# A change to a kernel

A Trainium2 kernel in Tile for eight cores. Each change is traced through the code before it is run; then its result is given, and at the end why.

## The inputs

From the reference program:

~~~python
D_MODEL = 1024
BATCH = 1
SEQ = 256
DEPTH = 1
DEC_BATCH = 1
DEC_SEQ = 2048
PAST_LEN = 128
CONV_WIDTH = D_MODEL // 2
CONV_GROUPS = 8
CONV_TAPS = 3
N_HEADS = 8
QK_NOPE_DIM = 64
QK_ROPE_DIM = 32
V_HEAD_DIM = 64
ATTN_WIDTH = N_HEADS * V_HEAD_DIM
Q_LORA_RANK = 384
KV_LORA_RANK = 256
MIX_WIDTH = CONV_WIDTH + ATTN_WIDTH
ROPE_THETA = 10000.0
Q_BLOCK = 128
NORM_EPS = 1e-6
SPLIT_SIZES = (CONV_WIDTH, CONV_WIDTH, CONV_WIDTH, CONV_WIDTH,
               Q_LORA_RANK, KV_LORA_RANK, QK_ROPE_DIM, ATTN_WIDTH)
IN_WIDTH = 4 * CONV_WIDTH + Q_LORA_RANK + KV_LORA_RANK + QK_ROPE_DIM + ATTN_WIDTH
kernel_name = "hymba_shortconv_mla_sandwich_encoder"
_drawn_inputs = setup_float32
def setup_float32(seed: int = 0) -> dict:
    key = jax.random.key(0)
    ks = jax.random.split(key, 12)
    f32 = jnp.float32
    nrm = lambda k, shp, scale: (jax.random.normal(k, shp, f32) * scale)
    return {
        "x_prompt": nrm(ks[0], (BATCH, SEQ, D_MODEL), 1.0),
        "x_sample": nrm(ks[1], (DEC_BATCH, DEC_SEQ, D_MODEL), 1.0),
        "norm_pre": 1.0 + nrm(ks[2], (DEPTH, D_MODEL), 0.02),
        "w_in": nrm(ks[3], (DEPTH, D_MODEL, IN_WIDTH), D_MODEL ** -0.5),
        "conv_w": nrm(ks[4], (DEPTH, CONV_TAPS, CONV_WIDTH), CONV_TAPS ** -0.5),
        "q_norm": 1.0 + nrm(ks[5], (DEPTH, Q_LORA_RANK), 0.02),
        "w_uq": nrm(ks[6], (DEPTH, Q_LORA_RANK, N_HEADS * (QK_NOPE_DIM + QK_ROPE_DIM)), Q_LORA_RANK ** -0.5),
        "kv_norm": 1.0 + nrm(ks[7], (DEPTH, KV_LORA_RANK), 0.02),
        "w_ukv": nrm(ks[8], (DEPTH, KV_LORA_RANK, N_HEADS * (QK_NOPE_DIM + V_HEAD_DIM)), KV_LORA_RANK ** -0.5),
        "w_out": nrm(ks[9], (DEPTH, MIX_WIDTH, D_MODEL), MIX_WIDTH ** -0.5),
        "norm_post": 1.0 + nrm(ks[10], (DEPTH, D_MODEL), 0.02),
    }
def setup_float32(seed=0):
    import zlib
    import numpy as np
    out = dict(_drawn_inputs(seed))
    spreads = {}
    factors = {'q_norm': 8.0, 'kv_norm': 8.0, 'norm_post': 4.123}
    for name, (base, spread) in spreads.items():
        noise = np.random.default_rng([zlib.crc32(name.encode()), seed]).standard_normal(out[name].shape)
        drawn = base * np.exp(spread * noise) if base else spread * noise
        out[name] = __import__('jax').numpy.asarray(drawn.astype(out[name].dtype))
    for name, factor in factors.items():
        out[name] = (out[name] * factor).astype(out[name].dtype)
    return out
def setup_inputs():
    return {k: jnp.asarray(v).astype(jnp.bfloat16) for k, v in setup_float32(0).items()}
~~~

## The kernel

This version passes the check below. Lines that stand in the diff are not repeated here, as marked.

~~~python
import math
import numpy as np
import concourse.bass as bass
import concourse.tile as tile
from concourse.libnrt import PhysicalAddress, get_dma_mask_from_physical, logical_to_physical_core_id
from concourse import mybir
F32 = mybir.dt.float32
F16 = mybir.dt.float16
BF = mybir.dt.bfloat16
AF = mybir.ActivationFunctionType
ALU = mybir.AluOpType
AX = mybir.AxisListType
ENG = mybir.EngineType
D = 1024
NT = 292
NK = 290
PO = 258
H = 8
EPS = 1e-6
GROUPS = [list(range(8))]
def input_shard_spec():
    return {}
def _tables():
    inv = 1.0 / (10000.0 ** (np.arange(0, 32, 2, dtype=np.float32) / 32.0))
    tab = np.ones((8, 128, 2 * NT + 1), np.float32)
    for r in range(8):
        pos = np.zeros(NT, np.float32)
        pos[1:257] = r * 256 + np.arange(256)
        pos[259:291] = r * 32 + np.arange(32)
        ang = (pos[None, :] * inv[:, None].astype(np.float32)).astype(np.float32)
        c, s = np.cos(ang), np.sin(ang)
        for j in range(4):
            tab[r, 32 * j : 32 * j + 32, 0:NT] = np.concatenate([c, c])
            tab[r, 32 * j : 32 * j + 32, NT : 2 * NT] = np.concatenate([-s, s])
        if r == 0:
            tab[r, 35, 2 * NT] = 0.0
            tab[r, 1, 2 * NT] = 0.0
        if r == 7:
            tab[r, 0, 2 * NT] = 0.0
            tab[r, 34, 2 * NT] = 0.0
    return tab
# ... lines 42 to 48 stand in the diff
        tc.psum_pool(name="ps", bufs=1) as ps,
        tc.manual_schedule(engines={ENG.PE, ENG.Activation, ENG.DVE, ENG.Pool, ENG.SP}),
    ):
        _body(tc, nc, ins, outs, tab_d, fold_d, cst, wk, ps)
def _body(tc, nc, ins, outs, tab_d, fold_d, cst, wk, ps):
    xs, xp = ins["x_sample"], ins["x_prompt"]
    w_in, w_uq, w_ukv, w_out = ins["w_in"], ins["w_uq"], ins["w_ukv"], ins["w_out"]
    y_p, y_s = outs
    state = {}
    def S():
        return ps.tile([128, 2, 512], F32, name="pS", tag="S", bufs=2)
    def Tt(dt=F32, shape=None):
# ... lines 61 to 70 stand in the diff
    ident_b = cst.tile([128, 128], BF, name="ident_b")
    warm = cst.tile([128, 512], BF, name="warm", tag="cv")
    ones256 = cst.tile([128, 128], BF, name="ones256")
    ones128 = cst.tile([128, 128], BF, name="ones128")
    lnc = cst.tile([128, 1], F32, name="lnc")
    def wtile(n, name):
        return cst.tile([128, 8, n], BF, name=name, tag=name)
    wkv, wql = wtile(288, "wkv"), wtile(384, "wql")
    wza, wzc, wu, wc, wb = (wtile(512, nm) for nm in ("wza", "wzc", "wu", "wc", "wb"))
    wukv = cst.tile([128, 2, 1024], BF, name="wukv", tag="wukv")
    wuq = cst.tile([128, 3, 768], BF, name="wuq", tag="wuq")
    wo = cst.tile([128, 8, D], BF, name="wo")
# ... lines 83 to 89 stand in the diff
    nc.gpsimd.dma_start(rows[11:13, :], ins["kv_norm"][0].rearrange("(k p) -> k p", p=128))
    nc.gpsimd.dma_start(rows[13:25, :], ins["conv_w"][0].rearrange("t (k p) -> (t k) p", p=128))
    pid = nc.partition_id([ENG.SP])
    pid_a = nc.partition_id([ENG.Activation])
# ... lines 94 to 111 stand in the diff
        nc.sync.dma_start(gpo[32 * j : 32 * j + 32, :], ins["norm_post"][0][js].partition_broadcast(32))
    nc.gpsimd.memset(ident[:], 0.0)
    nc.gpsimd.affine_select(
        out=ident[:], in_=ident[:], compare_op=ALU.not_equal, fill=1.0, base=0, pattern=[[-1, 128]], channel_multiplier=1
    )
    nc.vector.tensor_copy(ident_b[:], ident[:])
# ... lines 118 to 124 stand in the diff
    sqkv = cst.tile([128, 2, NT], BF, name="sqkv")
    wkp = cst.tile([128, 8, 128], BF, name="wkp", tag="wkp")
    wk_c = cst.tile([128, 2, 512], BF, name="wk_c")
    wqn = cst.tile([128, 3, 512], BF, name="wqn", tag="wqn")
# ... lines 129 to 135 stand in the diff
    nc.gpsimd.tensor_copy(wkp[:, :, 32:48], wkv[:, :, 272:288])
    nc.gpsimd.tensor_copy(wkp[:, :, 48:64], wkv[:, :, 256:272])
    for k in range(2):
        nc.gpsimd.tensor_copy(
            wk_c[:, k, :].rearrange("p (h d) -> p h d", d=64),
            wukv[:, k, :].rearrange("p (h e) -> p h e", e=128)[:, :, 0:64],
        )
    for k in range(3):
        src = wuq[:, k, :].rearrange("p (h e) -> p h e", e=96)
        pe = wqp[:, k, 0, :].rearrange("p (h e) -> p h e", e=32)
        sw = wqp[:, k, 1, :].rearrange("p (h e) -> p h e", e=32)
        nc.gpsimd.tensor_copy(pe, src[:, :, 64:96])
        nc.gpsimd.tensor_copy(sw[:, :, 0:16], src[:, :, 80:96])
        nc.gpsimd.tensor_copy(sw[:, :, 16:32], src[:, :, 64:80])
    for k in range(3):
        src = wuq[:, k, :].rearrange("p (h e) -> p h e", e=96)
        nc.gpsimd.tensor_copy(wqn[:, k, :].rearrange("p (h d) -> p h d", d=64), src[:, :, 0:64])
    pw = M(1)
    def spin(n):
        for _ in range(n):
            nc.tensor.matmul(pw[:], warm[:, 0:128], warm[:], start=True, stop=True)
    hT = cst.tile([128, 8, NT], F16, name="hT", tag="hT")
    scal = cst.tile([128, 25], F32, name="scal")
    sq_junk = cst.tile([128, D], BF, name="sq_junk")
    sq_junk2 = cst.tile([128, D], BF, name="sq_junk2", tag="gz")
    ss3 = [cst.tile([128, 1], F32, name=f"ssx{i}") for i in range(3)]
    ln3 = [cst.tile([128, 1], F32, name=f"lnx{i}") for i in range(3)]
    rs3 = [cst.tile([128, 1], F32, name=f"rsx{i}") for i in range(3)]
    dg3 = [cst.tile([128, 128], F16, name=f"dg{i}", tag=f"y{i}0") for i in range(3)]
    sizes = (128, 128, 36)
    def x_rstd(i):
        n = sizes[i]
        nc.scalar.activation(ln3[i][:n, :], ss3[i][:n, :], AF.Ln, scale=1.0 / D, bias=EPS)
        nc.scalar.activation(rs3[i][:n, :], ln3[i][:n, :], AF.Exp, scale=-0.5)
    def x_sq(i):
        n = sizes[i]
# ... lines 172 to 180 stand in the diff
        for k in range(8):
            nc.tensor.matmul(
                pt[:, k, 0:n], x_sb[i][:n, k * 128 : (k + 1) * 128], dg3[i][:n, :n], start=True, stop=True
            )
        return pt
# ... lines 186 to 191 stand in the diff
    nc.vector.scalar_tensor_tensor(
        sq_junk2[:], x_sb[1][:], 1.0, x_sb[1][:], ALU.mult, ALU.mult, accum_out=ss3[1][:]
    )
# ... lines 195 to 217 stand in the diff
    def proj2(w, jj):
        p = S()
        for e in range(2):
            proj(p[:, e, 0:NT], w, 2 * jj + e)
        return p
    rk = cst.tile([128, NT], F32, name="rk")
    mq = cst.tile([128, NT], F32, name="mq")
    latq = cst.tile([128, 3, NT], F16, name="latq")
    sqq = cst.tile([128, 3, NT], BF, name="sqq")
# ... lines 227 to 251 stand in the diff
    def k_up(jj):
        pk = S()
        for j2 in range(2):
# ... lines 255 to 267 stand in the diff
            nc.tensor.matmul(
                p[:, :], latkv[:, k, o : o + 128],
                wukv[:, k, :].rearrange("p (h e) -> p h e", e=128)[:, :, 64:128],
                start=(k == 0), stop=(k == 1),
            )
    k_up(0)
    k_up(1)
    KTa = cst.tile([97, 8, H, NK], F16, name="KTa")
    Va = cst.tile([128, 8, 2, H, 65], BF, name="Va")
    Vpa = cst.tile([128, 2, H, 65], BF, name="Vpa")
    gather = tc.collective(replica_groups=GROUPS, shared_outs=[KTa[:], Va[:], Vpa[:]], sems=2)
    cc = gather.__enter__()
    n = cc.remote_dma_broadcast_einops(
        KTa[:].rearrange("p r h t -> p r (h t)"), KT[:].rearrange("p h t -> p (h t)"),
        remote_sem=cc.sems[0], repeat="R p f -> S p R f",
    )
    wload(nc.gpsimd, wu, 0, 512)
    pqs.append(M(0)[:, 0:NT])
    proj(pqs[2], wql, 2)
    nc.scalar.activation(sqq[:, 2, :], pqs[2], AF.Square)
    pza = S()
    proj(pza[:, 0, 0:NT], wza, 0)
    pssq = M(1)
    for k in range(3):
        nc.tensor.matmul(pssq[:, 0:NT], ones128[:], sqq[:, k, :], start=(k == 0), stop=(k == 2))
    nc.scalar.activation(mq[:], pssq[:, 0:NT], AF.Ln, bias=3 * EPS)
    nc.scalar.activation(mq[:], mq[:], AF.Exp, scale=-0.5, bias=lnc[:, 0:1])
    for k in range(3):
        nc.vector.scalar_tensor_tensor(
            latq[:, k, :], pqs[k], scal[:, 8 + k : 9 + k], mq[:], ALU.mult, ALU.mult
        )
    proj(pza[:, 1, 0:NT], wza, 1)
    gz = cst.tile([128, 4, NT], BF, name="gz", tag="gz")
    gc = cst.tile([128, 4, NT], BF, name="gc")
    nc.scalar.activation(gz[:, 0:2, :], pza[:, :, 0:NT], AF.Silu)
    QT = cst.tile([97, H, NK], F16, name="QT")
    rab = cst.tile([128, 2, 2, NT], F16, name="rab", tag="rab")
    ra, rb = rab[:, 0], rab[:, 1]
    mixT = cst.tile([128, 8, NK], BF, name="mixT")
    tap = cst.tile([128, 3, NK], F32, name="tap", tag="wqp")
    cu = cst.tile([128, 4, NT], BF, name="cu", tag="wkp")
    cv = cst.tile([128, 4, NK], BF, name="cv", tag="cv")
    u_sb = cst.tile([128, 4, NT], BF, name="u_sb")
    def q_pe(e, dst, t0):
        p = S()
        for j in range(2):
            for k in range(3):
                nc.tensor.matmul(
                    p[:, j, 0:NT], wqp[:, k, e, j * 128 : j * 128 + 128], latq[:, k, :], start=(k == 0), stop=(k == 2)
                )
        nc.vector.tensor_tensor(
# ... lines 319 to 335 stand in the diff
    def conv_u(j):
        p = Tt()
        proj(p[:, 0:NT], wu, j)
        nc.scalar.activation(u_sb[:, j, :], p[:, 0:NT], AF.Copy)
    def conv_c(j):
        p = S()
        proj(p[:, 0, 0:NT], wc, j)
        wt = [scal[:, 13 + 4 * t + j : 14 + 4 * t + j] for t in range(3)]
        nc.vector.tensor_tensor(cu[:, j, :], p[:, 0, 0:NT], u_sb[:, j, :], ALU.mult)
        for t in range(3):
            nc.gpsimd.tensor_scalar_mul(tap[:, t, :], cu[:, j, t : t + NK], wt[t])
        nc.gpsimd.tensor_add(tap[:, 0, :], tap[:, 0, :], tap[:, 1, :])
        nc.gpsimd.tensor_add(tap[:, 0, :], tap[:, 0, :], tap[:, 2, :])
        nc.gpsimd.tensor_mul(cv[:, j, :], tap[:, 0, :], gc[:, j, 1 : 1 + NK])
    def conv_b(j):
        p = S()
        proj(p[:, 0, 0:NT], wb, j)
        nc.vector.tensor_tensor(mixT[:, j, :], p[:, 0, 1 : 1 + NK], cv[:, j, :], ALU.mult)
    gate(wza, gz, 1)
    q_pe(0, ra, 0)
    q_pe(1, rb, NT)
    for h in range(H):
        sl = slice(32 * (h % 4), 32 * (h % 4) + 32)
        (nc.vector if h < 4 else nc.gpsimd).tensor_tensor(
            QT[64:96, h, :], ra[sl, h // 4, 1 : 1 + NK], rb[sl, h // 4, 1 : 1 + NK], ALU.add
        )
    pv0, pv1, pv2 = M(0), M(1), Tt()
    v_up(0, pv0)
    v_up(1, pv1)
    v_up(2, pv2)
    nc.scalar.activation(V[:, 0, :, 0:64], pv0[:, :].rearrange("p (h d) -> p h d", d=64), AF.Copy)
    nc.scalar.activation(V[:, 1, :, 0:64], pv1[:, :].rearrange("p (h d) -> p h d", d=64), AF.Copy)
    nc.vector.tensor_copy(Vp[:, :, 0:64], pv2[0:32, :].rearrange("p (h d) -> p h d", d=64))
    m = cc.remote_dma_broadcast_einops(
        Va[:].rearrange("p r b h d -> p r (b h d)"), V[:].rearrange("p b h d -> p (b h d)"),
        remote_sem=cc.sems[1], repeat="R p f -> S p R f",
    )
    m += cc.remote_dma_broadcast_einops(
        Vpa[:].rearrange("p a h d -> p a (h d)"), Vp[:].rearrange("p h d -> p (h d)"),
        remote_sem=cc.sems[1], repeat="R (a p) f -> S (R p) a f", sizes={"a": 2},
    )
    wload(nc.gpsimd, wc, 1024, 1536)
    wload(nc.gpsimd, wb, 512, 1024)
    nc.gpsimd.dma_start(wo[:], w_out[0].rearrange("(k p) c -> p k c", p=128))
    nc.gpsimd.dma_start(gpost[:], ins["norm_post"][0].partition_broadcast(128))
    cc.wait_inc(cc.sems[0], n, acquire=[KTa[:]])
    cc.wait_inc(cc.sems[1], m, acquire=[Va[:], Vpa[:]])
    gather.__exit__(None, None, None)
    q_nope(0)
    q_nope(1)
# ... lines 386 to 394 stand in the diff
    PTs = [PTa[:, 0], PTa[:, 1], PTb[:]]
# ... lines 396 to 412 stand in the diff
        if c == 1:
            nm = wk.tile([128, 1], F16, name="nm", bufs=4)
# ... lines 415 to 462 stand in the diff
        nc.gpsimd.tensor_copy(
            KTp[:, a, :, :].rearrange("p h (r t) -> p h r t", t=16),
            KTa[:, :, :, PO + a * 16 : PO + a * 16 + 16].rearrange("p r h t -> p h r t"),
        )
    pst = {}
    def p_s():
        p = S()[:, 0]
        for h in range(H):
            nc.tensor.matmul(
                p[(h % 4) * 32 : (h % 4) * 32 + 32, (h // 4) * 256 : (h // 4) * 256 + 256],
                QT[0:96, h, PO : PO + 32], KTa[0:96, :, h, PO : PO + 32],
                start=True, stop=True, tile_position=(0, (h % 4) * 32), skip_group_check=True,
            )
        nm = cst.tile([128, 2], F16, name="nmp")
        nc.vector.tensor_reduce(nm[:], p.rearrange("p (g k) -> p g k", g=2), AX.X, ALU.max, negate=True)
        pst["nm"] = nm
    def p_row():
        pm = Tt()
        for g in range(2):
            nc.tensor.matmul(
                pm[:, g * 128 : g * 128 + 128], pst["nm"][:, g : g + 1].to_broadcast([128, 128]), ident[:],
                start=True, stop=True,
            )
        nc.scalar.activation(
            QT[96:97, :, PO : PO + 32], pm[96:97, 0:256].rearrange("p (h q) -> p h q", q=32), AF.Copy
        )
    def p_st():
        p = Tt()
        for a in range(2):
            for h in range(H):
                i = a * 8 + h
                nc.tensor.matmul(
                    p[:, i * 32 : i * 32 + 32], KTp[0:97, a, h, :],
                    QT[0:97, h, PO : PO + 32], start=True, stop=True,
                )
        ptp = cst.tile([128, 16, 32], BF, name="ptp")
        nc.scalar.activation(ptp[:], p[:].rearrange("p (k q) -> p k q", q=32), AF.Exp)
        pst["pt"] = ptp
    def p_pv():
        p = S()
        for h in range(H):
            for a in range(2):
                nc.tensor.matmul(
                    p[0:32, h // 4, (h % 4) * 65 : (h % 4) * 65 + 65], pst["pt"][:, a * 8 + h, :],
                    Vpa[:, a, h, :], start=(a == 0), stop=(a == 1),
                )
        rc = cst.tile([32, 2, 4], F32, name="rcp")
        ov = p[0:32, :, 0:260].rearrange("p g (h d) -> p g h d", d=65)
        nc.vector.reciprocal(rc[:], ov[:, :, :, 64])
        for g in range(2):
            nc.vector.tensor_tensor(
                att_p[:, g * 256 : g * 256 + 256].rearrange("p (h d) -> p h d", d=64),
                ov[:, g, :, 0:64], rc[:, g, :].unsqueeze(2).to_broadcast([32, 4, 64]), ALU.mult,
            )
    def p_t():
        pm = ps.tile([128, 4, 32], BF, name="pA", tag="S", bufs=2)
        for c in range(4):
            nc.tensor.transpose(pm[:, c, :], att_p[:, c * 128 : (c + 1) * 128], ident_b[0:32, 0:32])
# ... lines 521 to 560 stand in the diff
            for j in range(4):
                nc.tensor.matmul(
                    p[32 * j : 32 * j + 32, :], mixT[:, k, PO : PO + 32], wo[:, k, 256 * j : 256 * j + 256],
                    start=(k == 0), stop=(k == 7), tile_position=(0, 32 * j), skip_group_check=True,
                )
        ss = wk.tile([128, 1], F32, name="sso0")
        nc.scalar.activation(sq_junk[:, 0:256], p, AF.Square, accum_out=ss[:])
# ... lines 568 to 574 stand in the diff
        nc.scalar.activation(rstd[:], lnv[:], AF.Exp, scale=-0.5)
        t = yt[2][:, 0:256]
        nc.vector.scalar_tensor_tensor(t, pst["po"], rstd[:, 0:1], gpo[:], ALU.mult, ALU.mult)
        nc.vector.tensor_tensor(Y2[:], t, xpo[:], ALU.add)
    n = len(units)
    extra = {}
    for i, f in enumerate(
        [(conv_u, 2), (conv_c, 0), (conv_u, 3), (conv_c, 1), (conv_b, 0), (conv_c, 2), (conv_b, 1), (conv_c, 3),
         (conv_b, 2), None, (conv_b, 3)]
    ):
        if f:
# ... lines 586 to 593 stand in the diff
        if i + 1 < n and i % 4 != 1:
            row(i + 1)
        if i >= 1:
# ... lines 597 to 606 stand in the diff
        if i + 2 < n:
# ... lines 608 to 622 stand in the diff
    conv_u(0)
    s_pass(1, 0)
    conv_u(1)
    s_pass(1, 1)
# ... lines 627 to 647 stand in the diff
                logical_to_physical_core_id(arm.logical - rank + r, arm.node_id_4, trn_type="TRN2") for r in range(8)
            ]
            masks = [get_dma_mask_from_physical(p, phys[0]) for p in phys]
            if rank == 0:
                inc = sum(bin(m).count("1") for m in masks[1:])
# ... lines 653 to 663 stand in the diff
                            js, ps_ = slice(256 * j, 256 * j + 256), slice(32 * j, 32 * j + 32)
                            store(y_p[0, 0:32, js], Y2[ps_, :])
                            store(y_p[0, 32:256, js].rearrange("(r t) c -> t r c", t=32), Ya2[ps_, :, :])
            else:
# ... lines 668 to 675 stand in the diff
                        dst, src, remote_sem=cc2.sems[sem], pid=pa.pnc, routing_id=pa.rid, dma_engine_mask=masks[rank]
                    )
~~~

## The check

Each version is built for the chip and then run in the instruction-level simulator with its race detector on. The run must end, and the outputs must be finite and agree with the reference within bounds. A version can fail by a data race, a semaphore race, a deadlock, NaN or inf, wrong values, a read of memory that it has not written, or a refusal by the build. The simulator fills memory that was never written with NaN and refuses most reads of bytes that still belong to an earlier tile. Tile gives a tile its slot at its first write; tiles of one tag take their slots in the order in which the code first writes them, while other ready work may be reordered; a deadlock over slots is found when the kernel is built.

## Change 1, to the kernel above

~~~diff
--- before.py
+++ after.py
@@ -42,7 +42,8 @@
 def kernel(tc: tile.TileContext, ins: dict, outs: list) -> None:
     nc = tc.nc
     tab_d = nc.inline_tensor(_tables(), name="rope_tab")
-    fold_d = nc.inline_tensor(np.tile(np.eye(32, dtype=np.float32), (4, 4)), name="fold32")
+    fold_np = np.stack([np.tile(np.eye(32), (4, 4)), np.tile(np.eye(64), (2, 2))], axis=1).astype(np.float32)
+    fold_d = nc.inline_tensor(fold_np, name="fold")
     with (
         tc.sbuf_pool(name="cst", bufs=1) as cst,
         tc.sbuf_pool(name="wk", bufs=2) as wk,
@@ -61,10 +62,11 @@
         return ps.tile(shape or [128, 512], dt, name="pT", tag="T", bufs=2)
     def M(j, dt=F32, shape=None):
         return ps.tile(shape or [128, 512], dt, name=f"pM{j}", tag=f"M{j}")
-    x_sb = [cst.tile([128, D], BF, name=f"x{i}") for i in range(3)]
+    x_sb = [cst.tile([128, D], BF, name=f"x{i}", tag=f"x{i}") for i in range(3)]
     xpo = cst.tile([128, 256], BF, name="xpo")
     gpo = cst.tile([128, 256], BF, name="gpo")
-    fold = cst.tile([128, 128], F32, name="fold")
+    fold = cst.tile([128, 2, 128], F32, name="fold")
+    gpq = cst.tile([128, 512], BF, name="gpq")
     rows = cst.tile([25, 128], BF, name="rows")
     tab = cst.tile([128, 2 * NT + 1], F32, name="tab")
     ident = cst.tile([128, 128], F16, name="ident")
@@ -83,7 +85,9 @@
     gpost = cst.tile([128, D], BF, name="gpost")
     def wload(eng, t, c0, c1):
         eng.dma_start(t[:], w_in[0, :, c0:c1].rearrange("(k p) c -> p k c", p=128))
+    KT = cst.tile([97, H, NK], F16, name="KT")
     nc.vector.memset(warm[:], 0.0)
+    nc.vector.memset(KT[96:97, :, :], 1.0)
     nc.scalar.preload_act_table_set("natural_log_exp_and_others")
     nc.gpsimd.dma_start(rows[0:8, :], ins["norm_pre"][0].rearrange("(k p) -> k p", p=128))
     nc.gpsimd.dma_start(rows[8:11, :], ins["q_norm"][0].rearrange("(k p) -> k p", p=128))
@@ -94,18 +98,18 @@
     nc.sync.dma_start(x_sb[0][:], xs[0, bass.ds(pid * 256, 128), :])
     nc.scalar.dma_start(x_sb[1][:], xs[0, bass.ds(pid_a * 256 + 128, 128), :])
     nc.sync.dma_start(x_sb[2][2:34, :], xp[0, bass.ds(pid * 32, 32), :])
-    wload(nc.scalar, wkv, 2432, 2720)
-    nc.sync.dma_start(x_sb[2][0:1, :], xs[0, bass.ds((pid * 256 + 256) % 2048, 1), :])
-    nc.sync.dma_start(x_sb[2][35:36, :], xs[0, bass.ds((pid * 256 + 2047) % 2048, 1), :])
+    nc.scalar.dma_start(x_sb[2][0:1, :], xs[0, bass.ds((pid_a * 256 + 256) % 2048, 1), :])
     nc.sync.dma_start(x_sb[2][1:2, :], xp[0, bass.ds((pid * 32 + 255) % 256, 1), :])
+    nc.scalar.dma_start(x_sb[2][35:36, :], xs[0, bass.ds((pid_a * 256 + 2047) % 2048, 1), :])
     nc.sync.dma_start(x_sb[2][34:35, :], xp[0, bass.ds((pid * 32 + 32) % 256, 1), :])
+    wload(nc.sync, wkv, 2432, 2720)
     nc.sync.dma_start(tab[:], tab_d[bass.ds(pid, 1), :, :].rearrange("o p t -> (o p) t"))
     nc.sync.dma_start(wukv[:], w_ukv[0].rearrange("(k p) c -> p k c", p=128))
     wload(nc.sync, wql, 2048, 2432)
     nc.sync.dma_start(wuq[:], w_uq[0].rearrange("(k p) c -> p k c", p=128))
     wload(nc.sync, wza, 2720, 3232)
     wload(nc.sync, wzc, 1536, 2048)
-    nc.sync.dma_start(fold[:], fold_d[:, :])
+    nc.sync.dma_start(fold[:], fold_d[:, :, :])
     for j in range(4):
         js = slice(256 * j, 256 * j + 256)
         nc.sync.dma_start(xpo[32 * j : 32 * j + 32, :], xp[0, bass.ds(pid * 32, 32), js])
@@ -118,7 +122,6 @@
     nc.vector.memset(ones256[:], 1.0 / 256)
     nc.vector.memset(ones128[:], 1.0 / 128)
     nc.vector.memset(lnc[:], 0.5 * math.log(3.0) - 0.5 * math.log(96.0))
-    KT = cst.tile([97, H, NK], F16, name="KT")
     V = cst.tile([128, 2, H, 65], BF, name="V")
     Vp = cst.tile([32, H, 65], BF, name="Vp")
     latkv = cst.tile([128, 2, 388], F16, name="latkv")
@@ -129,7 +132,6 @@
     wqp = cst.tile([128, 3, 2, 256], BF, name="wqp", tag="wqp")
     nc.vector.memset(latkv[:, :, NT:388], 0.0)
     nc.gpsimd.memset(wkp[:, :, 64:128], 0.0)
-    nc.gpsimd.memset(KT[96:97, :, :], 1.0)
     nc.gpsimd.memset(V[:, :, :, 64:65], 1.0)
     nc.gpsimd.memset(Vp[:, :, 64:65], 1.0)
     nc.gpsimd.tensor_copy(wkp[:, :, 0:32], wkv[:, :, 256:288])
@@ -172,9 +174,8 @@
         nc.scalar.activation(sq_junk[:n, :], x_sb[i][:n, :], AF.Square, accum_out=ss3[i][:n, :])
     def x_diag(i):
         n = sizes[i]
-        if i == 2:
-            nc.vector.tensor_mul(rs3[i][:n, :], rs3[i][:n, :], tab[:n, 2 * NT : 2 * NT + 1])
-        nc.vector.tensor_scalar_mul(dg3[i][:n, :n], ident[:n, :n], rs3[i][:n, 0:1])
+        src = identm if i == 2 else ident
+        nc.scalar.activation(dg3[i][:n, :n], src[:n, :n], AF.Copy, scale=rs3[i][:n, 0:1])
     def x_t(i):
         n = sizes[i]
         pt = S()[:].rearrange("p a (b t) -> p (a b) t", t=128)
@@ -186,6 +187,7 @@
     def g_mul(dst, src, k0, k1):
         gb = scal[:, k0:k1].unsqueeze(2)
         nc.vector.tensor_tensor(dst, src, gb.to_broadcast(list(dst.shape)), ALU.mult)
+    identm = cst.tile([128, 36], F16, name="identm")
     spin(10)
     pr = M(0, BF, [128, 32])
     nc.tensor.transpose(pr[:, 0:25], rows[:, :], ident_b[0:25, 0:25])
@@ -195,23 +197,28 @@
     nc.vector.tensor_copy(scal[:], pr[:, 0:25])
     x_sq(0)
     x_rstd(0)
+    x_diag(0)
     x_rstd(1)
-    x_diag(0)
+    x_diag(1)
+    x_sq(2)
+    x_rstd(2)
     pt = x_t(0)
     spin(2)
-    x_diag(1)
-    g_mul(hT[:, :, 1:129], pt, 0, 8)
+    g_mul(hT[:, 0:4, 1:129], pt[:, 0:4, :], 0, 4)
+    g_mul(hT[:, 4:8, 1:129], pt[:, 4:8, :], 4, 8)
     pt = x_t(1)
     spin(3)
-    x_sq(2)
-    x_rstd(2)
+    g_mul(hT[:, 0:4, 129:257], pt[:, 0:4, :], 0, 4)
+    g_mul(hT[:, 4:8, 129:257], pt[:, 4:8, :], 4, 8)
+    xq2 = cst.tile([128, 2, 512], BF, name="xq2", tag="x1")
+    xq = [xq2[:, 0], xq2[:, 1]]
+    for e in range(2):
+        es, eq = slice(512 * e, 512 * e + 512), slice(64 * e, 64 * e + 64)
+        for j in range(2):
+            nc.sync.dma_start(xq[j][eq, :], xs[0, bass.ds(pid * 256 + 128 + 64 * j, 64), es])
+        nc.sync.dma_start(gpq[eq, :], ins["norm_post"][0][es].partition_broadcast(64))
+    nc.vector.tensor_scalar_mul(identm[0:36, :], ident[0:36, 0:36], tab[0:36, 2 * NT : 2 * NT + 1])
     x_diag(2)
-    g_mul(hT[:, 0:4, 129:257], pt[:, 0:4, :], 0, 4)
-    for k in range(4, 8):
-        nc.scalar.activation(hT[:, k, 129:257], pt[:, k, :], AF.Copy, scale=scal[:, k : k + 1])
-    pt = x_t(2)
-    g_mul(hT[:, :, 257:292], pt[:, :, 0:35], 0, 8)
-    g_mul(hT[:, :, 0:1], pt[:, :, 35:36], 0, 8)
     def proj(out, w, c):
         for k in range(8):
             nc.tensor.matmul(out, w[:, k, c * 128 : (c + 1) * 128], hT[:, k, :], start=(k == 0), stop=(k == 7))
@@ -227,25 +234,35 @@
     kr = cst.tile([32, 2, NT], F32, name="kr")
     kpe = cst.tile([32, NT], F16, name="kpe")
     pkv = S()
-    for k in range(2):
-        proj(pkv[:, k, 0:NT], wkv, k)
-    nc.scalar.activation(sqkv[:], pkv[:, :, 0:NT], AF.Square)
+    def proj_kv(c, t0, t1):
+        for k in range(8):
+            nc.tensor.matmul(
+                pkv[:, c, t0:t1], wkv[:, k, c * 128 : (c + 1) * 128], hT[:, k, t0:t1], start=(k == 0), stop=(k == 7)
+            )
+    proj_kv(0, 1, 257)
+    pt = x_t(2)
+    g_mul(hT[:, :, 257:292], pt[:, :, 0:35], 0, 8)
+    g_mul(hT[:, :, 0:1], pt[:, :, 35:36], 0, 8)
+    proj_kv(1, 1, 257)
+    proj_kv(0, 257, NT)
+    proj_kv(1, 257, NT)
+    nc.scalar.activation(sqkv[:, :, 1:NT], pkv[:, :, 1:NT], AF.Square)
     pkp = M(0)
     proj(pkp[:, 0:NT], wkp, 0)
     nc.vector.tensor_tensor(kr[:, 0, :], pkp[0:32, 0:NT], tab[0:32, 0:NT], ALU.mult)
     nc.vector.tensor_tensor(kr[:, 1, :], pkp[32:64, 0:NT], tab[32:64, NT : 2 * NT], ALU.mult)
     pss = M(1)
     for k in range(2):
-        nc.tensor.matmul(pss[:, 0:NT], ones256[:], sqkv[:, k, :], start=(k == 0), stop=(k == 1))
-    nc.scalar.activation(rk[:], pss[:, 0:NT], AF.Ln, bias=EPS)
-    nc.scalar.activation(rk[:], rk[:], AF.Exp, scale=-0.5)
+        nc.tensor.matmul(pss[:, 1:NT], ones256[:], sqkv[:, k, 1:NT], start=(k == 0), stop=(k == 1))
+    nc.scalar.activation(rk[:, 1:NT], pss[:, 1:NT], AF.Ln, bias=EPS)
+    nc.scalar.activation(rk[:, 1:NT], rk[:, 1:NT], AF.Exp, scale=-0.5)
     pqs = [Tt()[:, 0:NT], Tt()[:, 0:NT]]
     for k in range(2):
         proj(pqs[k], wql, k)
         nc.scalar.activation(sqq[:, k, :], pqs[k], AF.Square)
     for k in range(2):
         nc.vector.scalar_tensor_tensor(
-            latkv[:, k, 0:NT], pkv[:, k, 0:NT], scal[:, 11 + k : 12 + k], rk[:], ALU.mult, ALU.mult
+            latkv[:, k, 1:NT], pkv[:, k, 1:NT], scal[:, 11 + k : 12 + k], rk[:, 1:NT], ALU.mult, ALU.mult
         )
     nc.vector.tensor_tensor(kpe[:], kr[:, 0, :], kr[:, 1, :], ALU.add)
     nc.vector.tensor_copy(KT[64:96, :, :], kpe[:, 1 : 1 + NK].unsqueeze(1).to_broadcast([32, H, NK]))
@@ -255,13 +272,16 @@
             j = 2 * jj + j2
             for k in range(2):
                 nc.tensor.matmul(
-                    pk[:, j2, 0:NT], wk_c[:, k, j * 128 : (j + 1) * 128], latkv[:, k, 0:NT],
+                    pk[:, j2, 1:NT], wk_c[:, k, j * 128 : (j + 1) * 128], latkv[:, k, 1:NT],
                     start=(k == 0), stop=(k == 1),
                 )
-        for e in range(2):
-            sl = slice(64 * e, 64 * e + 64)
-            nc.vector.tensor_copy(KT[0:64, 4 * jj + e, :], pk[sl, 0, 1 : 1 + NK])
-            nc.scalar.activation(KT[0:64, 4 * jj + 2 + e, :], pk[sl, 1, 1 : 1 + NK], AF.Copy)
+        for j2 in range(2):
+            for e in range(2):
+                dst, src = KT[0:64, 4 * jj + 2 * j2 + e, :], pk[64 * e : 64 * e + 64, j2, 1 : 1 + NK]
+                if jj:
+                    nc.scalar.activation(dst, src, AF.Copy)
+                else:
+                    nc.vector.tensor_copy(dst, src)
     def v_up(j, p):
         o = (1, 129, 259)[j]
         for k in range(2):
@@ -319,17 +339,24 @@
             dst, p[:, :, 0:NT], tab[:, t0 : t0 + NT].unsqueeze(1).to_broadcast([128, 2, NT]), ALU.mult
         )
     def q_nope(jj):
-        p = S()
+        if jj:
+            pp = [Tt()[:], Tt()[:]]
+        else:
+            p = S()
+            pp = [p[:, 0], p[:, 1]]
         for j2 in range(2):
             j = 2 * jj + j2
             for k in range(3):
                 nc.tensor.matmul(
-                    p[:, j2, 0:NT], wqn[:, k, j * 128 : j * 128 + 128], latq[:, k, :], start=(k == 0), stop=(k == 2)
-                )
-        for e in range(2):
-            sl = slice(64 * e, 64 * e + 64)
-            nc.vector.tensor_copy(QT[0:64, 4 * jj + e, :], p[sl, 0, 1 : 1 + NK])
-            nc.scalar.activation(QT[0:64, 4 * jj + 2 + e, :], p[sl, 1, 1 : 1 + NK], AF.Copy)
+                    pp[j2][:, 0:NT], wqn[:, k, j * 128 : j * 128 + 128], latq[:, k, :], start=(k == 0), stop=(k == 2)
+                )
+        for j2 in range(2):
+            for e in range(2):
+                dst, src = QT[0:64, 4 * jj + 2 * j2 + e, :], pp[j2][64 * e : 64 * e + 64, 1 : 1 + NK]
+                if jj:
+                    nc.scalar.activation(dst, src, AF.Copy)
+                else:
+                    nc.vector.tensor_copy(dst, src)
     def gate(w, dst, jj):
         p = proj2(w, jj)
         nc.scalar.activation(dst[:, 2 * jj : 2 * jj + 2, :], p[:, :, 0:NT], AF.Silu)
@@ -386,9 +413,12 @@
     gate(wzc, gc, 0)
     gate(wzc, gc, 1)
     nc.scalar.preload_act_table_set("natural_log_exp_and_others")
-    units = [(b, h) for b in range(2) for h in range(H)]
+    units = [[(h, 0, 128, 0)] for h in range(H)]
+    for sub in range(2):
+        for h in (0, 1, 4, 5):
+            units.append([(h + 2 * e, 128 + 64 * sub, 64, 64 * e) for e in range(2)])
     att_all = cst.tile([128, 3, 512], BF, name="att_all", tag="wukv")
-    att = [att_all[:, 0], att_all[:, 1]]
+    att = [att_all[:, 0, 0:256], att_all[:, 0, 256:512], att_all[:, 1, 0:256], att_all[:, 1, 256:512]]
     att_p = att_all[0:32, 2]
     PTa = cst.tile([128, 2, 16, 128], BF, name="PTa", tag="wza")
     PTb = cst.tile([128, 16, 128], BF, name="PTb", tag="wql")
@@ -396,17 +426,17 @@
     PT = {}
     om = [M(j) for j in range(2)]
     def s_pass(i, c):
-        b, h = units[i]
         if c == 0:
             state[i] = wk.tile([128, 2], F32, name="nm2", bufs=4)
         nm2 = state[i]
         p = S()
         for e in range(2):
             r = 4 * c + 2 * e
-            nc.tensor.matmul(
-                p[:, e, :], QT[0:96, h, b * 128 : b * 128 + 128], KTa[0:96, r : r + 2, h, 0:256],
-                start=True, stop=True,
-            )
+            for h, q, nq, o in units[i]:
+                nc.tensor.matmul(
+                    p[o : o + nq, e, :], QT[0:96, h, q : q + nq], KTa[0:96, r : r + 2, h, 0:256],
+                    start=True, stop=True, tile_position=(0, o), skip_group_check=True,
+                )
         nc.vector.tensor_reduce(
             nm2[:, c : c + 1], p[:].rearrange("p a b -> p (a b)"), AX.X, ALU.max, negate=True
         )
@@ -415,48 +445,56 @@
             nc.vector.tensor_tensor(nm[:], nm2[:, 0:1], nm2[:, 1:2], ALU.min)
             state[i] = nm
     def row(i):
-        b, h = units[i]
+        h, q, nq, _ = units[i][0]
+        nh = len(units[i])
         pm = om[1 - (max(i - 2, 0) // 4) % 2][:, 384:512]
         nc.tensor.matmul(pm, state[i][:, 0:1].to_broadcast([128, 128]), ident[:], start=True, stop=True)
-        nc.scalar.activation(QT[96:97, h, b * 128 : b * 128 + 128], pm[96:97, :], AF.Copy)
+        nc.scalar.activation(
+            QT[96:97, h : h + 2 * nh - 1 : 2, q : q + nq], pm[96:97, :].rearrange("p (h q) -> p h q", q=nq), AF.Copy
+        )
     def st_pass(i, c):
-        b, h = units[i]
         pt = PTs[i % 3]
         PT[i] = pt
         p = Tt()
         for e in range(4):
             kt = 4 * c + e
             r, hf = kt // 2, kt % 2
-            nc.tensor.matmul(
-                p[:, e * 128 : e * 128 + 128], KTa[0:97, r, h, hf * 128 : hf * 128 + 128],
-                QT[0:97, h, b * 128 : b * 128 + 128], start=True, stop=True,
-            )
+            for h, q, nq, o in units[i]:
+                nc.tensor.matmul(
+                    p[:, e * 128 + o : e * 128 + o + nq], KTa[0:97, r, h, hf * 128 : hf * 128 + 128],
+                    QT[0:97, h, q : q + nq], start=True, stop=True,
+                )
         nc.scalar.activation(
             pt[:, 4 * c : 4 * c + 4, :], p[:].rearrange("p (k q) -> p k q", q=128), AF.Exp
         )
     def pv(i, half):
-        b, h = units[i]
-        hh = h % 4
-        o, pt = om[(i // 4) % 2][:, 0:260].rearrange("p (h d) -> p h d", d=65), PT[i]
+        g, hh = i // 4, i % 4
+        ob, pt = om[g % 2][:, 0:260].rearrange("p (h d) -> p h d", d=65), PT[i]
         for kt in range(8 * half, 8 * half + 8):
-            nc.tensor.matmul(
-                o[:, hh, :], pt[:, kt, :], Va[:, kt // 2, kt % 2, h, :], start=(kt == 0), stop=(kt == 15)
-            )
+            for h, q, nq, o in units[i]:
+                nc.tensor.matmul(
+                    ob[o : o + nq, hh, :], pt[:, kt, o : o + nq], Va[:, kt // 2, kt % 2, h, :],
+                    start=(kt == 0), stop=(kt == 15), tile_position=(0, o), skip_group_check=True,
+                )
         if hh == 3 and half == 1:
             rc = wk.tile([128, 4], F32, name="rc")
-            nc.vector.reciprocal(rc[:], o[:, :, 64])
+            nc.vector.reciprocal(rc[:], ob[:, :, 64])
             nc.vector.tensor_tensor(
-                att[b][:, (h - 3) * 64 : (h + 1) * 64].rearrange("p (h d) -> p h d", d=64),
-                o[:, :, 0:64], rc[:].unsqueeze(2).to_broadcast([128, 4, 64]), ALU.mult,
+                att[g].rearrange("p (h d) -> p h d", d=64),
+                ob[:, :, 0:64], rc[:].unsqueeze(2).to_broadcast([128, 4, 64]), ALU.mult,
             )
-    def att_t(b, g):
-        pm = ps.tile([128, 2, 128], BF, name="pA", tag="T" if (b, g) == (1, 1) else "S", bufs=2)
+    def att_t(g):
+        pm = ps.tile([128, 2, 128], BF, name="pA", tag="T" if g == 3 else "S", bufs=2)
         for e in range(2):
-            c = 2 * g + e
-            nc.tensor.transpose(pm[:, e, :], att[b][:, c * 128 : (c + 1) * 128], ident_b[:])
+            nc.tensor.transpose(pm[:, e, :], att[g][:, e * 128 : (e + 1) * 128], ident_b[:])
+        if g < 2:
+            ms, qs, gs, src = slice(4 + 2 * g, 6 + 2 * g), slice(0, 128), slice(1, 129), pm[:]
+        else:
+            ms, q = slice(4, 8), 128 + 64 * (g - 2)
+            qs, gs = slice(q, q + 64), slice(q + 1, q + 65)
+            src = pm[:].rearrange("p e (x q) -> p (e x) q", q=64)
         nc.vector.tensor_tensor(
-            mixT[:, 4 + 2 * g : 6 + 2 * g, b * 128 : b * 128 + 128], pm[:],
-            gz[:, 2 * g : 2 * g + 2, 1 + b * 128 : 129 + b * 128], ALU.mult,
+            mixT[:, ms, qs], src, gz[:, ms.start - 4 : ms.stop - 4, gs], ALU.mult
         )
     KTp = cst.tile([97, 2, H, 128], F16, name="KTp", tag="wuq")
     for a in range(2):
@@ -521,40 +559,62 @@
         nc.vector.tensor_tensor(
             mixT[:, 4:8, PO : PO + 32], pm[:], gz[:, :, PO + 1 : PO + 33], ALU.mult
         )
-    Y = [[cst.tile([128, 512], BF, name=f"Y{i}{e}", tag=f"y{i}{e}") for e in range(2)] for i in range(2)]
+    Y0 = [cst.tile([128, 512], BF, name=f"Y0{e}", tag=f"y{e}0") for e in range(2)]
+    Yq = [cst.tile([128, 512], BF, name=f"Yq{e}", tag=("y10", "yq1")[e]) for e in range(2)]
     Y2 = cst.tile([128, 256], BF, name="Y2", tag="y20")
-    Ya = [
-        [cst.tile([128, 8, 512], BF, name=f"Ya{i}{e}", tag=(("wu", "wc"), ("wb", "wzc"))[i][e]) for e in range(2)]
-        for i in range(2)
-    ]
+    Ya0 = [cst.tile([128, 8, 512], BF, name=f"Ya0{e}", tag=("wu", "wc")[e]) for e in range(2)]
+    Yaq = [cst.tile([128, 8, 512], BF, name=f"Yaq{e}", tag=("wb", "wzc")[e]) for e in range(2)]
     Ya2 = cst.tile([128, 7, 256], BF, name="Ya2", tag="wkv")
-    po = {}
     yt = [cst.tile([128, D], BF, name=f"yt{i}", tag=("wqn", "wqp", "rab")[i]) for i in range(3)]
-    def out_mm(i, e, ks):
-        if i not in po:
+    p0 = []
+    def out_mm(e):
+        if e == 0:
             p = S()
-            po[i] = [p[:, 0], p[:, 1]]
-        for k in ks:
+            p0.extend([p[:, 0], p[:, 1]])
+        for k in range(8):
             nc.tensor.matmul(
-                po[i][e], mixT[:, k, i * 128 : i * 128 + 128], wo[:, k, e * 512 : e * 512 + 512],
-                start=(k == 0), stop=(k == 7),
+                p0[e], mixT[:, k, 0:128], wo[:, k, e * 512 : e * 512 + 512], start=(k == 0), stop=(k == 7)
             )
-    def out_norm(i, w):
-        p = po[i]
+    def out_norm():
         ss = [wk.tile([128, 1], F32, name=f"sso{e}") for e in range(2)]
         bias = wk.tile([128, 1], F32, name="bias")
         lnv = wk.tile([128, 1], F32, name="lnv")
         rstd = wk.tile([128, 1], F32, name="rstd")
         for e in range(2):
-            nc.scalar.activation(sq_junk[:, e * 512 : e * 512 + 512], p[e], AF.Square, accum_out=ss[e][:])
+            nc.scalar.activation(sq_junk[:, e * 512 : e * 512 + 512], p0[e], AF.Square, accum_out=ss[e][:])
         nc.vector.tensor_scalar(bias[:], ss[0][:], 1.0 / D, EPS, ALU.mult, ALU.add)
         nc.scalar.activation(lnv[:], ss[1][:], AF.Ln, scale=1.0 / D, bias=bias[:, 0:1])
         nc.scalar.activation(rstd[:], lnv[:], AF.Exp, scale=-0.5)
-        t = yt[i]
-        for c in range(0, D, w):
-            cs, e, es = slice(c, c + w), c // 512, slice(c % 512, c % 512 + w)
-            nc.vector.scalar_tensor_tensor(t[:, cs], p[e][:, es], rstd[:, 0:1], gpost[:, cs], ALU.mult, ALU.mult)
-            nc.vector.tensor_tensor(Y[i][e][:, es], t[:, cs], x_sb[i][:, cs], ALU.add)
+        for e in range(2):
+            t, es = yt[0][:, e * 512 : e * 512 + 512], slice(e * 512, e * 512 + 512)
+            nc.vector.scalar_tensor_tensor(t, p0[e], rstd[:, 0:1], gpost[:, es], ALU.mult, ALU.mult)
+            nc.vector.tensor_tensor(Y0[e][:], t, x_sb[0][:, es], ALU.add)
+    pq = {}
+    def q_mm(j, ks):
+        if j not in pq:
+            pq[j] = S()[:, 0]
+        for k in ks:
+            for e in range(2):
+                nc.tensor.matmul(
+                    pq[j][64 * e : 64 * e + 64, :], mixT[:, k, 128 + 64 * j : 192 + 64 * j],
+                    wo[:, k, e * 512 : e * 512 + 512],
+                    start=(k == 0), stop=(k == 7), tile_position=(0, 64 * e), skip_group_check=True,
+                )
+    def q_sq(j):
+        ss = wk.tile([128, 1], F32, name="ssq")
+        nc.scalar.activation(sq_junk[:, 512 * j : 512 * j + 512], pq[j], AF.Square, accum_out=ss[:])
+        pst["ssq"] = ss
+    def q_norm(j):
+        pf = Tt()
+        nc.tensor.matmul(pf[:, 0:1], fold[:, 1, :], pst["ssq"][:], start=True, stop=True)
+        lnv = wk.tile([128, 1], F32, name="lnv")
+        rstd = wk.tile([128, 1], F32, name="rstd")
+        nc.scalar.activation(lnv[:], pf[:, 0:1], AF.Ln, scale=1.0 / D, bias=EPS)
+        nc.scalar.activation(rstd[:], lnv[:], AF.Exp, scale=-0.5)
+        for c in range(0, 512, 256):
+            t, cs = yt[1][:, 512 * j + c : 512 * j + c + 256], slice(c, c + 256)
+            nc.vector.scalar_tensor_tensor(t, pq[j][:, cs], rstd[:, 0:1], gpq[:, cs], ALU.mult, ALU.mult)
+            nc.vector.tensor_tensor(Yq[j][:, cs], t, xq[j][:, cs], ALU.add)
     def p_out():
         p = S()[:, 0, 0:256]
         for k in range(8):
@@ -568,7 +628,7 @@
         pst["po"], pst["ss"] = p, ss
     def p_norm():
         pf = Tt()
-        nc.tensor.matmul(pf[:, 0:1], fold[:], pst["ss"][:], start=True, stop=True)
+        nc.tensor.matmul(pf[:, 0:1], fold[:, 0, :], pst["ss"][:], start=True, stop=True)
         lnv = wk.tile([128, 1], F32, name="lnv")
         rstd = wk.tile([128, 1], F32, name="rstd")
         nc.scalar.activation(lnv[:], pf[:, 0:1], AF.Ln, scale=1.0 / D, bias=EPS)
@@ -586,8 +646,6 @@
             extra[i] = f
     def unit(i):
         st_pass(i, 0)
-        if i == n - 1:
-            out_norm(0, 512)
         if i + 2 < n:
             s_pass(i + 2, 0)
         st_pass(i, 1)
@@ -597,10 +655,8 @@
             pv(i - 1, 0)
         if i in extra:
             extra[i][0](extra[i][1])
-        if i == n - 2:
-            out_mm(0, 1, range(8))
-        if i == n - 1:
-            out_mm(1, 0, range(4))
+        for f in late.get((i, 0), ()):
+            f()
         st_pass(i, 2)
         if i + 1 < n and i % 4 == 1:
             row(i + 1)
@@ -608,15 +664,19 @@
             s_pass(i + 2, 1)
         if i >= 1:
             pv(i - 1, 1)
+        for f in late.get((i, 1), ()):
+            f()
         st_pass(i, 3)
-        if i == n - 3:
-            out_mm(0, 0, range(8))
-        if i == n - 1:
-            out_mm(1, 1, range(4))
         if i in (5, 9, 13):
-            att_t(units[i - 2][0], units[i - 2][1] // 4)
+            att_t(i // 4 - 1)
         for f in prompt.get(i, ()):
             f()
+    late = {
+        (n - 2, 0): [lambda: out_mm(0)],
+        (n - 2, 1): [lambda: out_mm(1)],
+        (n - 1, 0): [out_norm, lambda: q_mm(0, range(4))],
+        (n - 1, 1): [lambda: q_mm(0, range(4, 8)), lambda: q_sq(0)],
+    }
     prompt = {4: [p_s], 5: [p_row], 6: [p_st], 7: [p_pv], 8: [p_t], 11: [p_out], 12: [p_norm]}
     s_pass(0, 0)
     s_pass(0, 1)
@@ -627,21 +687,23 @@
     row(0)
     for i in range(12):
         unit(i)
-    shared = [t[:] for y in Ya for t in y] + [Ya2[:]]
-    with tc.collective(replica_groups=GROUPS, shared_outs=shared, sems=7) as cc2:
+    shared = [t[:] for t in Ya0 + Yaq] + [Ya2[:]]
+    with tc.collective(replica_groups=GROUPS, shared_outs=shared, sems=6) as cc2:
         for i in range(12, n):
             unit(i)
         pv(n - 1, 0)
+        q_norm(0)
         pv(n - 1, 1)
-        for e in range(2):
-            out_mm(1, e, (4, 5))
-        att_t(1, 1)
-        for e in range(2):
-            out_mm(1, e, (6, 7))
-        out_norm(1, 256)
+        q_mm(1, (0, 1))
+        att_t(3)
+        q_mm(1, (2, 3))
+        q_mm(1, range(4, 8))
+        q_sq(1)
+        q_norm(1)
         ys = y_s[0].rearrange("(r b p) d -> b p r d", b=2, p=128)
+        yq = y_s[0].rearrange("(r g q) (e c) -> g e q r c", g=4, q=64, e=2)
         store = nc.sync.dma_start
-        pieces = [(2, 0, 256, 0), (0, 0, 512, 1), (0, 512, 512, 2)] + [(1, 256 * q, 256, 3 + q) for q in range(4)]
+        pieces = [(3, 0, 256, 0), (0, 0, 512, 1), (0, 512, 512, 2), (1, 0, 512, 3), (2, 0, 256, 4), (2, 256, 256, 5)]
         for arm in tc.SwitchCoreId([ENG.Pool, ENG.SP]):
             rank = arm.logical % 8
             phys = [
@@ -653,11 +715,18 @@
                 cc2.wait_entry_barrier(synchronizes=shared)
                 for i, c, w, sem in pieces:
                     es = slice(c % 512, c % 512 + w)
-                    if i < 2:
-                        store(ys[i, :, 0, c : c + w], Y[i][c // 512][:, es])
-                        dst = Ya[i][c // 512][:, 0:7, es]
+                    if i == 0:
+                        store(ys[i, :, 0, c : c + w], Y0[c // 512][:, es])
+                        dst = Ya0[c // 512][:, 0:7, es]
                         cc2.wait_inc(cc2.sems[sem], inc, acquire=[dst])
                         store(ys[i, :, 1:8, c : c + w], dst)
+                    elif i < 3:
+                        for e in range(2):
+                            store(yq[1 + i, e, :, 0, es], Yq[i - 1][64 * e : 64 * e + 64, es])
+                        dst = Yaq[i - 1][:, 0:7, es]
+                        cc2.wait_inc(cc2.sems[sem], inc, acquire=[dst])
+                        for e in range(2):
+                            store(yq[1 + i, e, :, 1:8, es], Yaq[i - 1][64 * e : 64 * e + 64, 0:7, es])
                     else:
                         cc2.wait_inc(cc2.sems[sem], inc, acquire=[Ya2[:]])
                         for j in range(4):
@@ -668,8 +737,10 @@
                 pa = PhysicalAddress.from_phys(phys[0], node_id=arm.node_id_4)
                 for i, c, w, sem in pieces:
                     es = slice(c % 512, c % 512 + w)
-                    if i < 2:
-                        dst, src = Ya[i][c // 512][:, rank - 1, es], Y[i][c // 512][:, es]
+                    if i == 0:
+                        dst, src = Ya0[c // 512][:, rank - 1, es], Y0[c // 512][:, es]
+                    elif i < 3:
+                        dst, src = Yaq[i - 1][:, rank - 1, es], Yq[i - 1][:, es]
                     else:
                         dst, src = Ya2[:, rank - 1, :], Y2[:]
                     cc2.remote_dma(
~~~

### Trace

1. Hunks in order.
- `fold_np` stacks two patterns into (128, 2, 128), and `fold` grows to match. `gpq` is new, and `x_sb` gets tags `x0`..`x2`.
- `KT` and its ones row move earlier, to DVE. The loads of two x edge rows and `wkv` change queue.
- `x_diag` moves to Activation and takes `identm` for i = 2. `xq2` takes tag `x1`.
- `pkv` is projected in two column ranges, and `sqkv`, `rk`, `latkv`, `pss` and `pk` lose column 0.
- `k_up` and `q_nope` copies split by `jj`. `q_nope(1)` uses T banks.
- Units become 8 of one head plus 8 pairs of heads with 64 queries each. `row`, `st_pass`, `pv`, `att`, `att_t` follow.
- Output tiles become `Y0` (tags `y00`, `y10`), `Yq` (tags `y10`, `yq1`), `Ya0`, `Yaq`. `q_mm`, `q_sq`, `q_norm` are new.
- `late` replaces inline calls. The tail, `pieces`, `sems=6`, stores and sends change.

2. `fold`: `np.stack([np.tile(np.eye(32), (4, 4)), np.tile(np.eye(64), (2, 2))], axis=1)` joins two 128×128 arrays into (128, 2, 128), the shape of the tile and of `fold_d[:, :, :]`. `fold[:, 0, :]` sums four partition groups for the prompt and `fold[:, 1, :]` sums p and p+64 for `q_norm`. This closes.

3. Does any reader still use column 0 of the narrowed tiles? `latkv` is written in 1:292 and memset in 292:388. `k_up` reads 1:NT, and `v_up` reads from offsets 1, 129 and 259, the last ending at 387. `sqkv`, `pss` and `rk` are read from 1, and KT copies read `1 : 1 + NK`. No read touches column 0.

4. `pkv` groups: `proj_kv(0, 1, 257)` completes k = 0..7 in bank 0 before `proj_kv(0, 257, NT)` starts there. The Trainium skill's PSUM page says a starting matmul clears bits across the bank but leaves data. The first group is already complete, so its sums stay. hT columns 1:257 come from the four `g_mul` calls before, and 257:292 from `x_t(2)`, which precedes the second range. The S slots are pt(0), pt(1), pkv, pt(2): pkv waits for pt(0)'s `g_mul`, and pt(2) waits for pt(1)'s. Neither wait depends on pkv. This closes.

5. `identm`: DVE writes `identm[0:36, :]` from `ident` and `tab` before `x_diag(2)` reads `src[:36, :36]`. Row scaling by the mask, then by `rs3`, gives the same diagonal as before. The Activation copy takes a per-partition scale in SBUF, a form ScalarE has.

6. Tag `x1`: `xq2` follows `x_sb[1]`. Are there late readers of `x_sb[1]`? They are the `sq_junk2` squaring and `x_t(1)`. The former residual read `x_sb[i][:, cs]` is gone, and `out_norm` now names `x_sb[0]` only. The SP DMAs into `xq2` wait for `x_t(1)`, whose input comes from the Activation queue, so no cycle forms. Partitions 64e..64e+63 receive tokens 128+64j.. and columns 512e.., the layout `q_mm` produces. `gpq` matches it.

7. Units: n = 8 + 8 = 16. Unit 8 is [(0, 128, 64, 0), (2, 128, 64, 64)], unit 11 starts from head 5 and pairs head 7, and unit 15 covers queries 192..255. `row(8)` slices `0 : 3 : 2`, giving heads 0 and 2, and the 128 negated maxima split into two runs of 64. For unit 0 the slice is `0 : 1 : 2`, one head. `s_pass` and `pv` write partitions `o : o + nq` with position (0, o), matching the output start at 0 or 64, and the two halves use different quadrants. This closes.

8. `att_t`: for g = 2, att columns hold hh = 0..3 for heads 0, 1, 4, 5 in the low partitions and 2, 3, 6, 7 in the high ones. After transposition, `(e x)` runs heads 01, 23, 45, 67, which are chunks 4..7. Call times: i = 5, 9, 13 give g = 0, 1, 2, each after the `pv` of its last unit (3, 7, 11) at i = 4, 8, 12. So `q_mm(0, range(4, 8))` at unit 15 finds mixT columns 128:192 written. This closes.

9. PSUM at the end: `out_mm(0)` takes one S slot at unit 14. The last `s_pass` is of unit 15, called in `unit(13)`. `q_mm(0)` takes the other slot, and `q_mm(1)` needs p0's slot, freed after `out_norm`'s reads. `q_norm` and `att_t(3)` use T. No PSUM wait in these lines closes on itself.

10. Output tiles. The lines are `Y0 = [... tag=f"y{e}0") for e in range(2)]` and `Yq = [... tag=("y10", "yq1")[e]) ...]`. Evaluated, Y0[0] has `y00`, Y0[1] has `y10`, Yq[0] has `y10`, Yq[1] has `yq1`. Pool `cst` has `bufs=1`, and neither tile passes another count. So Y0[1] and Yq[0] share one slot, after `dg3[1]`, which also has `y10`. Are their lives disjoint? Before the change the four tiles had tags y00, y01, y10 and y11, all separate.

11. Order of first writes on `y10`: dg3[1] in `x_diag(1)`, last read in `x_t(1)`. Then Y0[1] in `out_norm`, called from `late[(15, 0)]`. Then Yq[0] in `q_norm(0)`, called after `pv(n - 1, 0)`. The first hand-over closes at `x_t(1)`.

12. The second hand-over: Yq[0]'s first `tensor_tensor(Yq[j][:, cs], ...)` on DVE needs the slot, so all accessors of Y0[1] must have finished. Those accessors are the DVE add in `out_norm`, and in the switch the store `store(ys[i, :, 0, c : c + w], Y0[c // 512][:, es])` for piece (0, 512, 512, 2) on rank 0, or the `remote_dma` with `src = Y0[c // 512][:, es]` on the other ranks. All of the latter come after `q_norm(0)` in the code.

13. Can the readers run ahead of the write? They stand in `for arm in tc.SwitchCoreId([ENG.Pool, ENG.SP])`, after `q_norm(0)` and `q_norm(1)`. The same block reads `Yq[i - 1]` for pieces (1, 0, 512, 3), (2, 0, 256, 4) and (2, 256, 256, 5). Conditional control flow is scheduled as one unit, so the block needs Yq[0] written before it is placed. Yq[0] needs the slot of Y0[1], and that slot is released only by the block. The chain is: `q_norm(0)` write, release of Y0[1], switch block, `q_norm(0)` write. It closes on itself.

14. Could the piece order inside the block rescue it, since piece 2 of Y0 precedes piece 3 of Yq? The block is one unit whatever its piece order, so it still needs the Yq[0] write ahead of its readers of Y0[1], and engine order is manual for all five engines. DVE also has `q_norm(1)` behind the blocked write. Nothing printed lets the release precede its own readers.

15. The rest: `pieces` uses semaphores 0..5, and `sems=6` agrees. `yq` has 8·4·64 = 2048 rows, and `1 + i` gives groups 2 and 3, tokens 128 and 192. Yaq takes `wb` and `wzc`, weights finished long before.

16. Weighing: steps 2 to 9 and 15 close. Step 13 is a cycle over the single `y10` slot that holds on every schedule and is met while the kernel is built, before any value exists. The forecast is a deadlock over slots, reported by the build.

Verdict before the run: it deadlocks (chance of passing: 4 in 100).

### Result

The version deadlocked.

~~~text
concourse.bass_interp.DeadlockException: Deadlock detected!
Tile Yq0_578 (needed by I-2037, InstTensorTensor from kernel.py::617) is waiting for a slot of tag 'y10' of pool 'cst' (bufs=1); all of that tag's slots are held by Y01_577.
If the tiles on a line above must be live at the same time, raise bufs= for their tag or give some of them another tag.
Core 0, ins I-2038, InstTensorScalarPtr from kernel.py::616 deadlocked waiting for instruction I-2037, InstTensorTensor from kernel.py::617 to start in instruction I-2038
Core 0, ins I-2039, InstTensorTensor from kernel.py::617 deadlocked waiting for instruction I-2038, InstTensorScalarPtr from kernel.py::616 to complete in instruction I-2039
Core 0, ins I-2057, InstReciprocal from kernel.py::481 deadlocked waiting for instruction I-2039, InstTensorTensor from kernel.py::617 to start in instruction I-2057
Core 0, ins I-2058, InstTensorTensor from kernel.py::482 deadlocked waiting for instruction I-2057, InstReciprocal from kernel.py::481 to complete in instruction I-2058
Core 0, ins I-2065, InstMatmult from kernel.py::489 deadlocked waiting for instruction I-2058, InstTensorTensor from kernel.py::482 to complete in instruction I-2065
Core 0, ins I-2066, InstMatmult from kernel.py::489 deadlocked waiting for instruction I-2058, InstTensorTensor from kernel.py::482 to complete in instruction I-2066
Core 0, ins I-2066, InstMatmult from kernel.py::489 deadlocked waiting for instruction I-2065, InstMatmult from kernel.py::489 to start in instruction I-2066
Core 0, ins I-2067, InstTensorTensor from kernel.py::496 deadlocked waiting for instruction I-2066, InstMatmult from kernel.py::489 to complete in instruction I-2067
Core 0, ins I-2067, InstTensorTensor from kernel.py::496 deadlocked waiting for instruction I-2065, InstMatmult from kernel.py::489 to complete in instruction I-2067
Core 0, ins I-2067, InstTensorTensor from kernels/kernel
~~~

## Trying a fix

Step 13 found it. I-2037 from kernel.py::617 is the add into Yq[0], tile Yq0_578; the single slot of 'y10' is held by Y01_577, Y0[1], whose store or send readers follow in the switch. The tag f"y{e}0" set it off. Y0[1] needs another slot; 'cv', dead after conv_b(3), adds no space.

~~~diff
--- before.py
+++ after.py
@@ -560,5 +560,5 @@
             mixT[:, 4:8, PO : PO + 32], pm[:], gz[:, :, PO + 1 : PO + 33], ALU.mult
         )
-    Y0 = [cst.tile([128, 512], BF, name=f"Y0{e}", tag=f"y{e}0") for e in range(2)]
+    Y0 = [cst.tile([128, 512], BF, name=f"Y0{e}", tag=("y00", "cv")[e]) for e in range(2)]
     Yq = [cst.tile([128, 512], BF, name=f"Yq{e}", tag=("y10", "yq1")[e]) for e in range(2)]
     Y2 = cst.tile([128, 256], BF, name="Y2", tag="y20")
~~~

Y0[1] now follows cv, whose last reader conv_b(3) runs in unit 10, before out_norm in unit 15. Yq[0] then follows only dg3[1], last read in x_t(1), so the cycle is gone. The cv slot holds 2320 bytes per partition against 1024 needed, so the SBUF total does not grow. The remaining risk is a fault that the deadlock hid in the new paired units or the output stores, which the trace found sound. Chance of passing: 84 in 100.

The patched version passed the check.

The run confirms that the build ends and that the outputs hold once `Y0[1]` stands on `cv`; the patched version was not run on a chip. The patch cures the fault. It gives up no part of the change: `Y0[1]` only has to follow the readers of `cv`, the last of them `conv_b(3)`, five units before `out_norm`. Another tag for `Yq[0]` instead would also part the two tiles.

## Why change 1 failed

The deciding rule rests on the account of slots under the check: a tile takes its slot at its first write, and a one-slot tag hands over only after every accessor of the holder, sends and stores in a later switch block included. Before the change, the four output tiles had the tags `y00`, `y01`, `y10` and `y11`, so no output tile waited for another one's store or send.

On a chip. The build stops while the instructions are being ordered, so no program exists and nothing reaches a chip.

The trace in hindsight. Steps 10, 12 and 13 decided it and hold. Step 14's doubt, whether the piece order inside the block could save the version, is settled by the failing run, where the add stayed stuck on the slot.

Step 6 leans on the remaining readers of `x_sb[1]` and step 15 on the last use of `wb`. The patched version keeps the lines that those steps closed, so its pass settles them for the check. No second fault showed.

To carry over. When a change retags output tiles in a `bufs=1` pool, expand each tag expression for every index and list the tiles per tag. For two tiles on one tag, check that the first one's last reader, sends and stores in a later switch block included, comes before the second one's first write.
